# A change to a kernel

A Trainium2 kernel in Tile. Each change is traced through the code before it is run; then its result is given, and at the end why.

## The inputs

From the reference program:

~~~python
D_MODEL = 1024
BATCH = 1
SEQ = 128
DEPTH = 2
DEC_BATCH = 1
DEC_SEQ = 1024
PAST_LEN = 128
GRID_W = 64
N_EVEN = (DEPTH + 1) // 2
N_ODD = DEPTH // 2
CONV_CH = D_MODEL // 2
FOURIER_CH = D_MODEL - CONV_CH
FOURIER_GROUPS = 4
FOURIER_GROUP_CH = FOURIER_CH // FOURIER_GROUPS
SSM_GROUP_CH = 16
SSM_GROUPS = D_MODEL // SSM_GROUP_CH
SSM_STATE = 64
D_FF = ((8 * D_MODEL + 3 * 256 - 1) // (3 * 256)) * 256
N_MOD = 6
RMS_EPS = 1e-6
LAMBDA_RE_MAX = -1e-4
kernel_name = 'bidir_conv_fourier_s5_prefix_dit'
_drawn_inputs = setup_inputs
def setup_inputs(seed: int = 0) -> dict:
    key = jax.random.key(seed)
    ks = jax.random.split(key, 24)
    f32 = jnp.float32
    def nrm(k, shape, s):
        return s * jax.random.normal(k, shape, f32)
    G, P, Hg = SSM_GROUPS, SSM_STATE, SSM_GROUP_CH
    lam_shape = (N_ODD, 2, G, P)
    return {
        'x_prompt': nrm(ks[0], (BATCH, SEQ, D_MODEL), 1.0),
        'x_sample': nrm(ks[1], (DEC_BATCH, DEC_SEQ, D_MODEL), 1.0),
        'state_ssm': nrm(ks[2], (DEC_BATCH, N_ODD, 2, G, P, 2), 0.5),
        'c': nrm(ks[3], (DEC_BATCH, D_MODEL), 1.0),
        'c_ctx': nrm(ks[4], (D_MODEL,), 1.0),
        'w_ada': nrm(ks[5], (DEPTH, D_MODEL, N_MOD * D_MODEL), 0.5 * D_MODEL ** -0.5),
        'b_ada': nrm(ks[6], (DEPTH, N_MOD * D_MODEL), 0.02),
        'norm1_g': 1.0 + nrm(ks[7], (DEPTH, D_MODEL), 0.02),
        'norm2_g': 1.0 + nrm(ks[8], (DEPTH, D_MODEL), 0.02),
        'final_g': 1.0 + nrm(ks[9], (D_MODEL,), 0.02),
        'w_in_mix': nrm(ks[10], (N_EVEN, D_MODEL, 3 * CONV_CH + FOURIER_CH), D_MODEL ** -0.5),
        'w_conv': nrm(ks[11], (N_EVEN, 3, CONV_CH), 3 ** -0.5),
        'w_out_mix': nrm(ks[12], (N_EVEN, CONV_CH + FOURIER_CH, D_MODEL), (CONV_CH + FOURIER_CH) ** -0.5),
        'ssm_lambda_re': -0.5 + nrm(ks[13], lam_shape, 0.01),
        'ssm_lambda_im': math.pi * jnp.arange(P, dtype=f32) + nrm(ks[14], lam_shape, 0.01),
        'ssm_log_step': jax.random.uniform(ks[15], (N_ODD, 2, G), f32, math.log(1e-3), math.log(1e-1)),
        'ssm_b_re': nrm(ks[16], (N_ODD, 2, G, P, Hg), (2 * Hg) ** -0.5),
        'ssm_b_im': nrm(ks[17], (N_ODD, 2, G, P, Hg), (2 * Hg) ** -0.5),
        'ssm_c_re': nrm(ks[18], (N_ODD, 2, G, Hg, P), (2 * P) ** -0.5),
        'ssm_c_im': nrm(ks[19], (N_ODD, 2, G, Hg, P), (2 * P) ** -0.5),
        'ssm_d': nrm(ks[20], (N_ODD, D_MODEL), 1.0),
        'w_glu': nrm(ks[21], (N_ODD, D_MODEL, 2 * D_MODEL), D_MODEL ** -0.5),
        'w_ffn_in': nrm(ks[22], (DEPTH, D_MODEL, 2 * D_FF), D_MODEL ** -0.5),
        'w_ffn_out': nrm(ks[23], (DEPTH, D_FF, D_MODEL), D_FF ** -0.5),
    }
def setup_inputs(seed=0):
    import zlib
    import numpy as np
    out = dict(_drawn_inputs(seed))
    spreads = {}
    factors = {'norm1_g': 2.916,
     'norm2_g': 7.542,
     'final_g': 8.098,
     'ssm_lambda_re': 20.704,
     'ssm_c_re': 21.6,
     'state_ssm': 8.0,
     'ssm_c_im': 8.0}
    for name, (base, spread) in spreads.items():
        noise = np.random.default_rng([zlib.crc32(name.encode()), seed]).standard_normal(out[name].shape)
        drawn = base * np.exp(spread * noise) if base else spread * noise
        out[name] = __import__('jax').numpy.asarray(drawn.astype(out[name].dtype))
    for name, factor in factors.items():
        out[name] = (out[name] * factor).astype(out[name].dtype)
    return out
~~~

## The kernel

This version passes the check below. Parts that the changes do not touch are left out, as marked.

~~~python
import math
from contextlib import ExitStack
import numpy as np
import concourse.bass as bass
import concourse.tile as tile
from concourse import mybir
from concourse.masks import make_identity
from concourse._compat import with_exitstack
F32 = mybir.dt.float32
F32R = mybir.dt.float32r
I32 = mybir.dt.int32
AF = mybir.ActivationFunctionType
OP = mybir.AluOpType
PSUM = bass.MemoryType.PSUM
DRAM = bass.MemoryType.DRAM
D = 1024
NF = D // 128
LAT = 1024
CTX = 128
TOK = LAT + CTX
CW = 384
NCH = TOK // CW
DFF = 2816
NH = DFF // 128
GRID = 64
EPS = 1e-6
T8 = 8
NC_LAT = LAT // T8
NC_CTX = CTX // T8
UW = NC_CTX + 1 + NC_LAT
W = UW + 1
LX = NC_CTX + 1
SLOT = 8 * W
def segs(ch):
    lo, hi = ch * CW, (ch + 1) * CW
    out = []
    if lo < LAT:
        out.append((lo, min(hi, LAT), 0))
    if hi > LAT:
        out.append((max(lo, LAT), hi, 1))
    return out
# ... lines 42 to 49 left out
):
    nc = tc.nc
    V, S, G, PE = nc.vector, nc.scalar, nc.gpsimd, nc.tensor
    uid = [0]
    def nm(p):
        uid[0] += 1
        return f"{p}{uid[0]}"
    const = ctx.enter_context(tc.tile_pool(name="const", bufs=1))
    dram = ctx.enter_context(tc.tile_pool(name="dram", bufs=1, space=DRAM))
    psp = ctx.enter_context(tc.tile_pool(name="psp", bufs=1, space=PSUM))
    wp = ctx.enter_context(tc.tile_pool(name="wp", bufs=2))
    xp = ctx.enter_context(tc.tile_pool(name="xp", bufs=8))
    rqp = ctx.enter_context(tc.tile_pool(name="rqp", bufs=16))
    def bank(p="mm"):
        return psp.tile([128, 512], F32, tag="mm", name=nm(p), bufs=6)
    def aux(p="ax"):
        return psp.tile([128, 512], F32, tag="ax", name=nm(p), bufs=2)
    def xtile(p="x"):
        return xp.tile([128, TOK], F32, tag="x", name=nm(p))
    ident = const.tile([128, 128], F32, name="ident")
    make_identity(nc, ident)
    ones = const.tile([128, 1], F32, name="ones")
    V.memset(ones, 1.0)
    vec_a = const.tile([128, 96], F32, name="vec_a")
    vec_b = const.tile([128, 64], F32, name="vec_b")
    modt = [const.tile([128, 48, 2], F32, name=f"modt{l}") for l in range(2)]
    scale_t = [const.tile([128, 4, 8, 2], F32, name=f"scalet{l}") for l in range(2)]
    cond = const.tile([128, 8, 32], F32, name="cond")
    sel = const.tile([128, 2], F32, name="sel")
    N1, N2, FG, WC = 0, 16, 32, 40
    NVB = 52
    def load_w(src, k0, nk, c0, ncol):
        raw = wp.tile([128, 1024], F32, tag="wraw", name=nm("wraw"))
        r3 = raw[:, :nk * ncol].rearrange("p (k c) -> p k c", k=nk)
        nc.sync.dma_start(r3, src[k0 * 128:(k0 + nk) * 128, c0:c0 + ncol].rearrange("(k p) c -> p k c", p=128))
        hi = wp.tile([128, 1024], F32R, tag="whi", name=nm("whi"))
        lo = wp.tile([128, 1024], F32R, tag="wlo", name=nm("wlo"))
        n = nk * ncol
        S.activation(hi[:, :n], raw[:, :n], AF.Copy)
        V.tensor_sub(lo[:, :n], raw[:, :n], hi[:, :n].bitcast(F32))
        return (hi[:, :n].rearrange("p (k c) -> p k c", k=nk), lo[:, :n].rearrange("p (k c) -> p k c", k=nk))
    def mm3(ps, w, wk, wc, xs, start, stop):
        wh = w[0][:, wk, wc:wc + 128]
        wl = w[1][:, wk, wc:wc + 128]
        PE.matmul(ps, wh, xs[0], start=start, stop=False)
        PE.matmul(ps, wh, xs[1], start=False, stop=False)
        PE.matmul(ps, wl, xs[0], start=False, stop=stop)
    def gemm_tile(w, wc, h, ch):
        ps = bank()
        for k in range(NF):
            mm3(ps[:, :CW], w, k, wc, h[k][ch], k == 0, k == NF - 1)
        return ps[:, :CW]
    class Pools:
        def __init__(self, hp, act, tmp, nt=4, na=24, ns=0):
            self.hp, self.act, self.tmp, self.nt, self.na, self.ns = hp, act, tmp, nt, na, ns
        def a(self, p, dt=F32):
            return self.act.tile([128, CW], dt, tag="a", name=nm(p), bufs=self.na)
        def h(self, p, dt=F32):
            return self.hp.tile([128, CW], dt, tag="h", name=nm(p), bufs=48)
        def s(self, p, dt=F32):
            return self.act.tile([128, CW], dt, tag="s", name=nm(p), bufs=self.ns) if self.ns else self.a(p, dt)
        def t(self, p):
            return self.tmp.tile([128, CW], F32, tag="tmp", name=nm(p), bufs=self.nt)
        def pair(self, p, src, lo_eng=None, alloc=None):
            alloc = alloc or self.h
            hi, lo = alloc(p + "h", F32R), alloc(p + "l", F32R)
            S.activation(hi, src, AF.Copy)
            (lo_eng or V).tensor_sub(lo, src, hi.bitcast(F32))
            return hi, lo
    def rsqrt(v, n):
        i1 = rqp.tile([128, 12], I32, tag="rq", name=nm("rq"))
        i2 = rqp.tile([128, 12], I32, tag="rq", name=nm("rq"))
        a = rqp.tile([128, 12], F32, tag="rq", name=nm("rq"))
        V.tensor_scalar(i1[:, :n], v.bitcast(I32), 1, None, op0=OP.arith_shift_right)
        V.tensor_scalar(i2[:, :n], i1[:, :n], -1.0, 1597463007.0, op0=OP.mult, op1=OP.add)
        y = i2[:, :n].bitcast(F32)
        for _ in range(3):
            V.tensor_mul(a[:, :n], y, y)
            V.scalar_tensor_tensor(a[:, :n], a[:, :n], -0.5, v, op0=OP.mult, op1=OP.mult)
            V.scalar_tensor_tensor(y, a[:, :n], 1.5, y, op0=OP.add, op1=OP.mult)
        return y
    class Norm:
        def __init__(self, alloc):
            self.alloc, self.r, self.sq, self.ssq = alloc, {}, {}, {}
        def add(self, xt, f, ch):
            lo, hi = ch * CW, (ch + 1) * CW
            if f == 0:
                self.ssq[ch] = self.alloc("ssq")
                S.activation(self.ssq[ch], xt[:, lo:hi], AF.Square)
                return
            sq = self.alloc("sq")
            S.activation(sq, xt[:, lo:hi], AF.Square)
            if f < NF - 1:
                G.tensor_add(self.ssq[ch], self.ssq[ch], sq)
            else:
                self.sq[ch] = sq
        def finish(self, ch):
            ps = aux("nst")
            ssq, sq = self.ssq.pop(ch), self.sq.pop(ch)
            for j in range(3):
                for part in (ssq, sq):
                    PE.matmul(ps[:, j:j + 1], part[:, j * 128:(j + 1) * 128], ones, start=part is not sq, stop=part is sq)
            v = rqp.tile([128, 12], F32, tag="rq", name=nm("v"))
            V.tensor_scalar(v[:, :3], ps[:, :3], 1.0 / D, EPS, op0=OP.mult, op1=OP.add)
            self.r[ch] = rsqrt(v[:, :3], 3)
        def scale(self, ch):
            return spread(self.r[ch])
    def spread(r):
        rb = aux("nrb")
        for j in range(3):
            PE.transpose(rb[:, j * 128:(j + 1) * 128], r[:, j:j + 1].to_broadcast([128, 128]), ident)
        return rb
    def modulated(P, rb, ch, xs, l, which, h):
        sc = scale_t[l]
        lo, hi = ch * CW, (ch + 1) * CW
        for f in range(NF):
            t = P.t("t")
            V.tensor_mul(t, xs[f][:, lo:hi], rb[:, :CW])
            for a, b, s in segs(ch):
                S.activation(t[:, a - lo:b - lo], t[:, a - lo:b - lo], AF.Identity,
                             scale=sc[:, which, f, s:s + 1], bias=modt[l][:, 24 * which + f, s:s + 1])
            h[f][ch] = P.pair("h", t, G if f % 2 else V)
    def newh():
        return [[None] * NCH for _ in range(NF)]
    def vectors(P):
        ra = P.t("ra")[:, :128]
        nc.scalar.dma_start(ra[:96], b_ada.rearrange("l (r p) -> (l r) p", p=128))
        pa = aux()
        PE.transpose(pa[:, :96], ra[:96], ident[:96, :96])
        V.tensor_copy(vec_a, pa[:, :96])
        rb = P.t("rb")[:, :128]
        nc.scalar.dma_start(rb[0:8], c.rearrange("o (r p) -> (o r) p", p=128))
        nc.scalar.dma_start(rb[8:16], c_ctx.rearrange("(r p) -> r p", p=128))
        nc.scalar.dma_start(rb[16:32], norm1_g.rearrange("l (r p) -> (l r) p", p=128))
        nc.scalar.dma_start(rb[32:48], norm2_g.rearrange("l (r p) -> (l r) p", p=128))
        nc.scalar.dma_start(rb[48:56], final_g.rearrange("(r p) -> r p", p=128))
        nc.scalar.dma_start(rb[56:68], w_conv.rearrange("o t (r p) -> (o t r) p", p=128))
        pb = aux()
        PE.transpose(pb[:, :68], rb[:68], ident[:68, :68])
        V.tensor_copy(vec_b[:, :NVB], pb[:, 16:68])
        V.memset(cond, 0.0)
        S.activation(cond[:, :, 0:2], pb[:, :16].rearrange("p (s k) -> p k s", s=2), AF.Silu)
        V.memset(sel, 0.0)
        for j in range(4):
            V.tensor_copy(sel[32 * j:32 * j + 2, :], ident[32 * j:32 * j + 2, 32 * j:32 * j + 2])
    def ada_slice(P, l, s, eng=None):
        ps = aux("ada")
        for k in range(8):
            raw = P.s("araw")
            (eng or nc.sync).dma_start(raw, w_ada[l, k * 128:(k + 1) * 128, s * CW:(s + 1) * CW])
            j = k % 4
            PE.matmul(ps[32 * j:32 * j + 32, :CW], cond[:, k, :], raw, start=(k < 4), stop=(k >= 4))
        row = P.t("arow")
        S.activation(row, ps[:, :CW], AF.Copy)
        yield
        po = aux("adat")
        for i in range(3):
            PE.matmul(po[:, 2 * i:2 * i + 2], row[:, 128 * i:128 * i + 128], sel, start=True, stop=True)
        V.tensor_add(modt[l][:, 3 * s:3 * s + 3, :], po[:, :6].rearrange("p (i s) -> p i s", s=2),
                     vec_a[:, 48 * l + 3 * s:48 * l + 3 * s + 3, None].to_broadcast([128, 3, 2]))
    def ada_load(pool, l, s):
        raw = pool.tile([128, 8, 128], F32, tag="araw", name=nm("araw"), bufs=1)
        nc.scalar.dma_start(raw, w_ada[l, :, s * 128:s * 128 + 128].rearrange("(k p) c -> p k c", p=128))
        return raw
    def ada_block(pool, l, s, raw):
        ps = aux("ada")
        for k in range(8):
            j = k % 4
            PE.matmul(ps[32 * j:32 * j + 32, :128], cond[:, k, :], raw[:, k, :], start=(k < 4), stop=(k >= 4))
        row = pool.tile([128, 128], F32, tag="arow", name=nm("arow"), bufs=2)
        S.activation(row, ps[:, :128], AF.Copy)
        yield
        po = aux("adat")
        PE.matmul(po[:, 0:2], row, sel, start=True, stop=True)
        V.tensor_scalar(modt[l][:, s, :], po[:, 0:2], vec_a[:, 48 * l + s:48 * l + s + 1], None, op0=OP.add)
    def ada_scale(l, which):
        V.tensor_scalar(scale_t[l][:, which], modt[l][:, 24 * which + 8:24 * which + 16, :], 1.0, None, op0=OP.add)
        g0 = (N1 if which == 0 else N2) + 8 * l
        V.tensor_mul(scale_t[l][:, which], scale_t[l][:, which],
                     vec_b[:, g0:g0 + 8, None].to_broadcast([128, 8, 2]))
    def gate(l, which, f, s):
        return modt[l][:, 24 * which + 16 + f, s:s + 1]
    sgn_col = const.tile([128, 1], F32, name="sgn_col")
    nc.scalar.dma_start(sgn_col, dft_edge)
    def mixer(P, big, x, h, norm2, hn):
        def bslot(p):
            return big.tile([128, TOK], F32, tag="b", name=nm(p))
        small = P.tmp.tile([128, 256], F32, tag="dsm", name="dsm", bufs=1)
        nc.scalar.dma_start(small, dft_small)
        z = []
        zps = P.tmp.tile([128, 512], F32, tag="zps", name="zps", bufs=1)
        zed = P.tmp.tile([128, 4, 2], F32, tag="zed", name="zed", bufs=1)
        s_l = 1.0 / math.sqrt(LAT * 128)
        def four_in(i):
            w = load_w(w_in_mix[0], 0, NF, 1536 + i * 128, 128)
            ft = bslot("f")
            for ch in range(NCH):
                S.activation(ft[:, ch * CW:(ch + 1) * CW], gemm_tile(w, 0, h, ch), AF.Copy)
            fo = bslot("ff")
            V.tensor_add(fo[:, 1:512], ft[:, 1:512], ft[:, 1023:512:-1])
            V.tensor_copy(fo[:, 0:513:512], ft[:, 0:513:512])
            V.memset(fo[:, 513:514], 0.0)
            V.tensor_sub(fo[:, 514:1025], ft[:, 1:512], ft[:, 1023:512:-1])
            return ft, fo
        def channel_dft(i, ft, fo):
            zt = [P.a("z") for _ in range(3)]
            for g in range(3):
                ps = aux("cd")
                for j in range(3):
                    q = 3 * g + j
                    src = ft[:, LAT:TOK] if q == 8 else fo[:, q * 128 + (q >= 4):q * 128 + 128 + (q >= 4)]
                    PE.matmul(ps[:, j * 128:(j + 1) * 128], src, small[:, 128:256] if 4 <= q < 8 else small[:, 0:128],
                              start=True, stop=True)
                S.activation(zt[g], ps[:, :CW], AF.Copy)
            ps = aux("cd")
            PE.matmul(ps[:, :128], ft[:, LAT:TOK], small[:, 128:256], start=True, stop=True)
            PE.matmul(ps[:, 128:129], small[:, :128], fo[:, 512:513], start=True, stop=True)
            S.activation(zps[:, i * 128:(i + 1) * 128], ps[:, :128], AF.Copy, scale=-1.0)
            S.activation(zed[:, i, 0:1], ps[:, 128:129], AF.Copy, scale=s_l)
            S.activation(zed[:, i, 1:2], ps[:, 128:129], AF.Copy, scale=-s_l)
            z.append([zt[q // 3][:, (q % 3) * 128:(q % 3 + 1) * 128] for q in range(9)])
        def conv_part(i, between):
            wg = load_w(w_in_mix[0], 0, NF, i * 128, 128)
            wv = load_w(w_in_mix[0], 0, NF, 1024 + i * 128, 128)
            qs = []
            for ch in range(NCH):
                gs = P.t("gs")
                S.activation(gs, gemm_tile(wg, 0, h, ch), AF.Copy)
                V.tensor_mul(gs, gs, gemm_tile(wv, 0, h, ch))
                q = P.a("q")
                S.activation(q, gs, AF.Copy, scale=vec_b[:, WC + 4 + i:WC + 5 + i])
                for a, b, s in segs(ch):
                    wd = CTX if s else GRID
                    qv = q[:, a - ch * CW:b - ch * CW].rearrange("p (r w) -> p r w", w=wd)
                    pv = gs[:, a - ch * CW:b - ch * CW].rearrange("p (r w) -> p r w", w=wd)
                    V.scalar_tensor_tensor(qv[:, :, 1:], pv[:, :, :wd - 1], vec_b[:, WC + i:WC + i + 1],
                                           qv[:, :, 1:], op0=OP.mult, op1=OP.add)
                    V.scalar_tensor_tensor(qv[:, :, :wd - 1], pv[:, :, 1:], vec_b[:, WC + 8 + i:WC + 9 + i],
                                           qv[:, :, :wd - 1], op0=OP.mult, op1=OP.add)
                qs.append(q)
            between()
            wo = load_w(w_in_mix[0], 0, NF, 512 + i * 128, 128)
            for ch in range(NCH):
                V.tensor_mul(qs[ch], qs[ch], gemm_tile(wo, 0, h, ch))
            between()
            return qs
        ada = []
        def ada_next():
            if ada:
                next(ada.pop(), None)
            if ns[0] < 16:
                ada.append(ada_slice(P, 0, ns[0], nc.scalar))
                next(ada[0])
                ns[0] += 1
        ns = [6]
# ... lines 305 to 313 left out
        for i in range(1, 4):
            cv.append(conv_part(i, ada_next))
        ada_next()
        ada_scale(0, 1)
        dc = [bslot("dc") for _ in range(4)]
        for half in range(2):
            for m, src in enumerate((dft_cos, dft_sin)):
                nc.scalar.dma_start(dc[2 * m + half][:, :1024].rearrange("p (k c) -> p k c", k=2),
                                    src[half * 256:(half + 1) * 256].rearrange("(k p) c -> p k c", p=128))
        y = newh()
        for i in range(4):
            pc, pn, pp = bank("pc"), bank("pn"), aux("pp")
            for j in range(4):
                PE.matmul(pc, z[i][j], dc[j // 2][:, (j % 2) * 512:(j % 2) * 512 + 512], start=(j == 0), stop=(j == 3))
# ... lines 328 to 335 left out
            for e in range(2):
                S.activation(yf[:, e:512:2], pc[:, e::2], AF.Identity, scale=s_l, bias=zed[:, i, e:e + 1])
            S.activation(yf[:, 512:513], pp[:, 128:129], AF.Identity, scale=s_l, bias=zed[:, i, 0:1])
            V.scalar_tensor_tensor(yf[:, 1023:512:-1], pn[:, 1:], s_l, yf[:, 1:512], op0=OP.mult, op1=OP.add)
            V.scalar_tensor_tensor(yf[:, 0:512], pn, -s_l, yf[:, 0:512], op0=OP.mult, op1=OP.add)
            S.activation(yf[:, LAT:TOK], pp[:, :128], AF.Copy, scale=1.0 / 128)
            for ch in range(NCH):
                y[i][ch] = P.pair("y", cv[i][ch])
            for ch in range(NCH):
                y[4 + i][ch] = P.pair("y", yf[:, ch * CW:(ch + 1) * CW])
        for ch in range(NCH):
            for o in range(NF):
                w = load_w(w_out_mix[0], 0, NF, o * 128, 128)
                update(x, o, ch, gemm_tile(w, 0, y, ch), 0, 0)
                norm2.add(x[o], o, ch)
                if ch and o == 0:
                    norm2.finish(ch - 1)
                if ch and o == 1:
                    modulated(P, norm2.scale(ch - 1), ch - 1, x, 0, 1, hn)
        norm2.finish(NCH - 1)
        modulated(P, norm2.scale(NCH - 1), NCH - 1, x, 0, 1, hn)
    def update(x, o, ch, ps, l, which):
        for a, b, s in segs(ch):
            V.scalar_tensor_tensor(x[o][:, a:b], ps[:, a - ch * CW:b - ch * CW], gate(l, which, o, s),
                                   x[o][:, a:b], op0=OP.mult, op1=OP.add)
    def ffn(P, l, x, h, norm_next, steps=None, nsteps=0, at_end=None, per_chunk=None):
        hid = {}
        done = [0.0, 0.0]
        def pump(work):
            done[0] += work
            while steps is not None and done[1] < nsteps * min(1.0, done[0] / (NH * NCH * 2 * 24 + NH * NF * NCH * 3)):
                done[1] += 1
                next(steps, None)
        def inner(j):
            wg = load_w(w_ffn_in[l], 0, NF, j * 128, 128)
            wu = load_w(w_ffn_in[l], 0, NF, DFF + j * 128, 128)
            hid[j] = []
            for ch in range(NCH):
                sg = P.t("sg")
                S.activation(sg, gemm_tile(wg, 0, h, ch), AF.Silu)
                pump(24)
                V.tensor_mul(sg, sg, gemm_tile(wu, 0, h, ch))
                hid[j].append(P.pair("hid", sg, alloc=P.a))
                pump(24)
# ... lines 380 to 408 left out
    rho = const.tile([128, 64], F32, name="rho")
    e_d = dram.tile([8, 2, 128, 1024], F32, name="e_d")
    f_d = dram.tile([8, 2, 128, 1024], F32, name="f_d")
    t_d = dram.tile([8, 2, 128, 8 * W], F32, name="t_d")
    m_d = dram.tile([8, 16, T8, 8, 128], F32, name="m_d")
    u_d = dram.tile([8, 128, T8, UW], F32, name="u_d")
    yd_d = dram.tile([8, 128, T8, UW], F32, name="yd_d")
    x_d = dram.tile([8, 128, TOK], F32, name="x_d")
    def exp_poly(P, x, n):
        def t(p, dt=F32):
            return P.s(p, dt)[:, :n]
# ... lines 420 to 422 left out
        V.tensor_scalar(k, xc, 1.4426950408889634, 12582912.0, op0=OP.mult, op1=OP.add)
# ... lines 424 to 428 left out
        V.tensor_scalar(p, r, cs[7], None, op0=OP.mult)
# ... lines 430 to 433 left out
        V.tensor_scalar(k, k, 127.0, 8388608.0, op0=OP.add, op1=OP.mult)
        V.tensor_copy(ki, k)
        V.scalar_tensor_tensor(p, p, 1.0, ki.bitcast(F32), op0=OP.add, op1=OP.mult)
        return p
    def sincos(P, a, n):
        def t(p):
            return P.s(p)[:, :n]
# ... lines 441 to 460 left out
        V.tensor_scalar(sn, z, c_s[8], None, op0=OP.mult)
# ... lines 462 to 465 left out
        V.scalar_tensor_tensor(sn, sn, 1.0, r, op0=OP.add, op1=OP.mult)
        V.tensor_scalar(cn, z, c_c[9], None, op0=OP.mult)
# ... lines 468 to 471 left out
        V.tensor_scalar(cn, cn, 1.0, None, op0=OP.add)
        return sn, cn
    def state_layout(dst0, dst1, dup):
        ps = aux("sl")
        PE.transpose(ps[:, :128], dup, ident)
        V.tensor_copy(dst0, ps[0:64, 0:64])
        V.tensor_copy(dst1, ps[64:128, 64:128])
    class Tables:
        def __init__(self, pool):
            def t(n, k):
                return pool.tile([128, k, 64], F32, name=n, bufs=1)
            self.pf = [t("pf0", 10), t("pf1", 10)]
            self.pe = [t("pe0", 8), t("pe1", 8)]
            self.t2 = [t("t20", 8), t("t21", 8)]
            self.w = [t("w0", 1), t("w1", 1)]
        def build(self, P, pool):
            def sm(p, k=1):
                return pool.tile([128, k, 64], F32, tag=p, name=nm(p), bufs=1)
            lam = []
            for i, src in enumerate((ssm_lambda_re, ssm_lambda_im)):
                dup = pool.tile([128, 128], F32, tag="dup", name=nm("dup"), bufs=2)
# ... lines 493 to 562 left out
            yield
    def cmul(dst, a, b, c, d, tmp, op):
        V.tensor_mul(dst, a, b)
        V.tensor_mul(tmp, c, d)
        V.tensor_tensor(dst, dst, tmp, op=op)
    def table_steps(P, pool, tb):
        dcol = pool.tile([64, 32], F32, name="dcol", bufs=1)
        idb = pool.tile([64, 16], F32, name="idb", bufs=1)
# ... lines 571 to 574 left out
        def wt(p):
            return pool.tile([128, CW], F32, tag="wt", name=nm(p), bufs=4)
        def fetch(f):
            raw, nat = [], []
            for i in range(2):
                br = pool.tile([128, 8, 16], F32, tag=f"br{i}", name=nm("br"), bufs=1)
# ... lines 581 to 590 left out
        def prepare(f, raw, nat):
# ... lines 592 to 595 left out
            for i in range(2):
                ctt = pool.tile([128, 8, 16], F32, tag=f"ct{i}", name=nm("ct"), bufs=1)
                S.activation(ctt.rearrange("p g c -> p (g c)"), ps[:, 128 * i:128 * i + 128], AF.Copy)
                ct.append(ctt)
                bb.append(pool.tile([128, 8, 16], F32, tag=f"bb{i}", name=nm("bb"), bufs=1))
# ... lines 601 to 605 left out
        def batch(f, q, ct, bb):
            g0, l0 = 8 * f + 2 * q, 2 * q
            B = [bb[i][:, l0:l0 + 2, :, None].to_broadcast([128, 2, 16, 8]) for i in range(2)]
            C = [ct[i][:, l0:l0 + 2, None, :].to_broadcast([128, 2, 10, 16]) for i in range(2)]
# ... lines 610 to 643 left out
            def level(k):
                n = min(2 ** k, W - 2 ** k)
                o = 2 ** k
                cb = [t2[i][:, :, k:k + 1].to_broadcast([128, 2, n]) for i in range(2)]
                tmp = P.s("tm")[:, :2 * n].rearrange("p (g c) -> p g c", g=2)
                cmul(tt[0][:, :, o:o + n], tt[0][:, :, 0:n], cb[0], tt[1][:, :, 0:n], cb[1], tmp, OP.subtract)
                cmul(tt[1][:, :, o:o + n], tt[1][:, :, 0:n], cb[0], tt[0][:, :, 0:n], cb[1], tmp, OP.add)
# ... lines 651 to 691 left out
        raw, ns, ada = ada_load(pool, 1, 0), 0, []
# ... lines 693 to 709 left out
    class S5In:
        def __init__(self, pool, x, norm):
            self.pool, self.x, self.norm = pool, x, norm
            self.us = [pool.tile([128, SLOT], F32, tag=tag, name=nm("u"), bufs=S5.BUFS[tag])[:, :T8 * UW]
                       .rearrange("p (t c) -> p t c", t=T8) for tag in ("D", "D", "D", "D", "re", "re", "re", "tp")]
            for f in range(NF):
                self.last = G.memset(self.us[f][:, :, NC_CTX:LX], 0.0)
        def chunk(self, ch, then=None):
            lo, hi = ch * CW, (ch + 1) * CW
            rb = self.norm.scale(ch)
            for f in range(NF):
                t = self.pool.tile([128, CW], F32, tag="t", name=nm("t"), bufs=4)
# ... lines 722 to 731 left out
    class S5:
        def __init__(self, pool, x):
            self.pools, self.x = [pool], x
            self.st, self.e, self.tab, self.u, self.m, self.d0, self.zp = {}, {}, {}, {}, {}, {}, {}
            self.smask = pool.tile([128, W], F32, name="smask", bufs=1)
            G.memset(self.smask, 1.0)
            G.memset(self.smask[:, 0:1], 0.0)
            G.memset(self.smask[0:64, LX:LX + 1], 0.0)
            G.memset(self.smask[64:128, NC_LAT + 1:NC_LAT + 2], 0.0)
            for f in range(2):
                self.load_t(f)
            self.decay(0)
        def begin(self, P, pool):
            self.P = P
            self.pools.append(pool)
            self.fin = [P.tmp.tile([128, 64], F32, name=f"fin{i}", bufs=1) for i in range(2)]
            self.fz = [[P.tmp.tile([128, 1024], F32, name=f"fz{d}{i}", bufs=1) for i in range(2)] for d in range(2)]
            self.load_e(0)
        def states(self):
            P = self.P
            self.h0 = [P.tmp.tile([128, 2, 64], F32, name=f"h0{i}", bufs=1) for i in range(2)]
# ... lines 753 to 766 left out
        BUFS = {"U": 3, "T": 4, "d0": 2, "D": 4, "re": 3, "tp": 1, "yz": 4}
        def t(self, tag, p):
            return self.pools[tag in ("U", "yz")].tile([128, SLOT], F32, tag=tag, name=nm(p),
                                                                         bufs=self.BUFS[tag])
        @staticmethod
        def g3(t, w=W):
            return t[:, :8 * w].rearrange("p (g c) -> p g c", g=8)
        def load_e(self, f):
            e = []
            for i in range(2):
                et = wp.tile([128, 1024], F32, tag=("wraw", "whi")[i], name=nm("E"))
                nc.sync.dma_start(et, e_d[f, i])
                e.append(et)
            self.e[f] = e
        def load_t(self, f):
            tt = []
            for i in range(2):
                ttt = self.t("T", "T")
                nc.sync.dma_start(ttt, t_d[f, i])
                tt.append(ttt)
            self.tab[f] = tt
        def load_in(self, f):
            u = self.t("U", "U")
            nc.sync.dma_start(self.g3(u, UW), bass.AP(tensor=u_d.tensor, offset=u_d[f].offset,
                                                      ap=[[UW, 128], [16 * T8 * UW, 8], [1, UW]]))
            self.u[f] = self.g3(u, UW)
        def load_out(self, f):
            m = wp.tile([128, 1024], F32, tag="wlo", name=nm("M"))
            nc.sync.dma_start(m, m_d[f].rearrange("c t g n -> (c t) (g n)"))
            for d in range(2):
                for i in range(2):
                    nc.sync.dma_start(self.fz[d][i][64 * d:64 * d + 64], f_d[f, i, 64 * d:64 * d + 64])
            self.m[f] = m
        def decay(self, f):
            d0 = self.t("d0", "d0")
            for g in range(8):
                S.activation(self.g3(d0)[:, g, :], self.smask, AF.Copy, scale=rho[:, 8 * f + g:8 * f + g + 1])
            self.d0[f] = d0
# ... lines 805 to 822 left out
        def rot(self, tt, a, b, op_re, op_im):
            re, tmp = self.t("re", "re"), self.t("tp", "tp")
            V.tensor_mul(re, tt[0], a)
            V.tensor_mul(tmp, tt[1], b)
            V.tensor_tensor(re, re, tmp, op=op_re)
            V.tensor_mul(b, tt[0], b)
            V.tensor_mul(a, tt[1], a)
            V.tensor_tensor(b, b, a, op=op_im)
            return re, b
        def scan(self, f):
            tt, ds = self.st[f]
            d0 = self.d0.pop(f)
            r = self.rot(tt, ds[0], ds[1], OP.add, OP.subtract)
            for i in range(2):
                V.tensor_tensor_scan(r[i], d0, r[i], 0.0, op0=OP.mult, op1=OP.add)
            z = self.rot(tt, r[0], r[1], OP.subtract, OP.add)
            self.st[f] = z
        def back(self, f):
            z, u3, m = self.st.pop(f), self.u.pop(f), self.m.pop(f)
            yt = self.t("yz", "y")
            for b0, nb in ((0, 3), (3, 3), (6, 2)):
                ps = bank("Y")
                for j in range(nb):
                    g = b0 + j
# ... lines 847 to 862 left out
        def gelu(self, f):
            zt = xtile("z")
            zv = self.g3(self.zp.pop(f), UW)
            S.activation(zt[:, :LAT].rearrange("p (t c) -> p t c", t=T8), zv[:, :, LX:], AF.Gelu_apprx_tanh)
            S.activation(zt[:, LAT:].rearrange("p (t c) -> p t c", t=T8), zv[:, :, :NC_CTX], AF.Gelu_apprx_tanh)
            return zt
        def spill(self, f):
            xs = self.t("yz", "xs")
            for a, b in ((0, LAT), (LAT, TOK)):
                G.tensor_scalar(xs[:, a:b].rearrange("p (t c) -> p t c", t=T8),
                                self.x[f][:, a:b].rearrange("p (c t) -> p t c", t=T8), 1.0, 0.0, op0=OP.mult, op1=OP.add)
            nc.gpsimd.dma_start(x_d[f], xs[:, :TOK])
        def run(self, after):
            z = []
            self.front(0)
            for f in range(NF):
# ... lines 879 to 890 left out
                if f > 1:
                    z.append(self.gelu(f - 2))
                with tc.issue_after(after.ins if hasattr(after, "ins") else after):
                    self.spill(f)
            self.back(NF - 1)
            z += [self.gelu(f) for f in (NF - 2, NF - 1)]
            return z
    def states_out(P, fin):
        st = P.t("st")[0:64, :256].rearrange("g (d p r) -> g d p r", d=2, r=2)
        for i in range(2):
            ps = aux("fin")
            PE.transpose(ps[:64, :128], fin[i], ident)
            V.tensor_copy(st[:, :, :, i], ps[:64, :128].rearrange("g (d p) -> g d p", d=2))
        nc.sync.dma_start(new_state[0, 0].rearrange("d g p r -> g d (p r)"),
                          st.rearrange("g d p r -> g d (p r)"))
    def glu(P, z, x, norm, hn):
        for ch in range(NCH):
            for i in range(NF):
                wg = load_w(w_glu[0], 0, NF, D + i * 128, 128)
                wa = load_w(w_glu[0], 0, NF, i * 128, 128)
                sg = P.t("sg")
                S.activation(sg, gemm_tile(wg, 0, z, ch), AF.Sigmoid)
                pa = gemm_tile(wa, 0, z, ch)
                lo = ch * CW
                for a, b, s in segs(ch):
                    V.scalar_tensor_tensor(sg[:, a - lo:b - lo], pa[:, a - lo:b - lo], gate(1, 0, i, s),
                                           sg[:, a - lo:b - lo], op0=OP.mult, op1=OP.mult)
                V.tensor_add(x[i][:, lo:lo + CW], x[i][:, lo:lo + CW], sg)
                norm.add(x[i], i, ch)
                if ch and i == 0:
                    norm.finish(ch - 1)
                    modulated(P, norm.scale(ch - 1), ch - 1, x, 1, 1, hn)
        norm.finish(NCH - 1)
        modulated(P, norm.scale(NCH - 1), NCH - 1, x, 1, 1, hn)
    def final_out(P, op, norm, x, ch):
        r = norm.r[ch]
        lo = ch * CW
        for half in range(2):
            pss = [bank("fo") for _ in range(3)]
            for q in range(4):
                f = 4 * half + q
                t = P.t("t")
                V.tensor_scalar(t, x[f][:, lo:lo + CW], vec_b[:, FG + f:FG + f + 1], None, op0=OP.mult)
                for j in range(3):
                    PE.transpose(pss[j][:, q * 128:(q + 1) * 128], t[:, j * 128:(j + 1) * 128], ident)
            for j in range(3):
                o = op.tile([128, 512], F32, tag="o", name=nm("o"))
                if j == 1:
                    V.tensor_scalar(o, pss[j], r[:, j:j + 1], None, op0=OP.mult)
                else:
                    S.activation(o, pss[j], AF.Copy, scale=r[:, j:j + 1])
                b = 3 * ch + j
                cs = slice(half * 512, half * 512 + 512)
                if b < 8:
                    nc.sync.dma_start(y_sample[0].rearrange("(c t) d -> t c d", t=T8)[b, :, cs], o)
                else:
                    for t in range(T8):
                        nc.sync.dma_start(y_prompt[0].rearrange("(c t) d -> t c d", t=T8)[t, :, cs],
                                          o[16 * t:16 * t + 16, :])
    x = [xtile() for _ in range(NF)]
    with ExitStack() as right:
        hp = right.enter_context(tc.tile_pool(name="hp", bufs=1, side="right", reuse_waits="tile"))
        with tc.tile_pool(name="act0", bufs=1, reuse_waits="tile") as act, \
                tc.tile_pool(name="tmp0", bufs=2, reuse_waits="tile") as tmp0, tc.tile_pool(name="big0", bufs=5, reuse_waits="tile") as big0:
            P = Pools(hp, act, tmp0, 3)
            vectors(P)
            raws = []
            v9 = rqp.tile([128, 12], F32, tag="rq", name="v9")
            for i in range(9):
                r = [P.a("xr") for _ in range(3)]
                src = x_sample[0, i * 128:(i + 1) * 128, :] if i < 8 else x_prompt[0]
                for q in range(3):
                    n = min(CW, D - q * CW)
                    nc.sync.dma_start(r[q][:, :n], src[:, q * CW:q * CW + n])
                raws.append(r)
            ada = []
            for s in range(6):
                ada.append(ada_slice(P, 0, s))
                next(ada[-1])
                if s:
                    next(ada.pop(0), None)
            for i in range(9):
                sq = big0.tile([128, TOK], F32, tag="b", name=nm("sq"))
                for q in range(3):
                    n = min(CW, D - q * CW)
                    S.activation(sq[:, q * CW:q * CW + n], raws[i][q][:, :n], AF.Square)
                V.tensor_reduce(v9[:, i:i + 1], sq[:, :D], axis=mybir.AxisListType.X, op=OP.add)
            V.tensor_scalar(v9[:, :9], v9[:, :9], 1.0 / D, EPS, op0=OP.mult, op1=OP.add)
            r9 = rsqrt(v9[:, :9], 9)
            for ch in range(NCH):
                for f in range(NF):
                    ps = bank()
                    for j in range(3):
                        PE.transpose(ps[:, j * 128:(j + 1) * 128],
                                     raws[3 * ch + j][f // 3][:, (f % 3) * 128:(f % 3 + 1) * 128], ident)
                    if f % 2:
                        V.tensor_copy(x[f][:, ch * CW:(ch + 1) * CW], ps[:, :CW])
                    else:
                        S.activation(x[f][:, ch * CW:(ch + 1) * CW], ps[:, :CW], AF.Copy)
            next(ada.pop(0), None)
            ada_scale(0, 0)
            h = newh()
            for ch in range(NCH):
                modulated(P, spread(r9[:, 3 * ch:3 * ch + 3]), ch, x, 0, 0, h)
            n2 = Norm(P.a)
            hn = newh()
            mixer(P, big0, x, h, n2, hn)
            h = hn
            if stop_after == "mixer":
                for f in range(NF):
                    nc.sync.dma_start(dbg[f], x[f])
                return
        with tc.tile_pool(name="act1", bufs=1, reuse_waits="tile") as act, \
                tc.tile_pool(name="tmp1", bufs=2, reuse_waits="tile") as tmp1, tc.tile_pool(name="tab", bufs=1, reuse_waits="tile") as tab:
            P = Pools(hp, act, tmp1, 3, 18, 7)
            n3 = Norm(None)
            tb = Tables(tab)
            def fill():
                with tc.tile_pool(name="tb0", bufs=5, reuse_waits="tile") as tb0:
                    yield from tb.build(P, tb0)
                with tc.tile_pool(name="wk", bufs=1, reuse_waits="tile") as wk:
                    g = table_steps(P, wk, tb)
                    yield from g
                    ada_scale(1, 0)
                    ada_scale(1, 1)
                    yield
            s5 = {}
            def at_end():
                right.pop_all().close()
                np3 = left.enter_context(tc.tile_pool(name="np3", bufs=1, reuse_waits="tile"))
                n3.alloc = lambda p: np3.tile([128, CW], F32, tag=p, name=nm(p), bufs=3)
                s5["big"] = right.enter_context(tc.tile_pool(name="big1", bufs=1, side="right", reuse_waits="tile"))
                s5["run"] = S5(s5["big"], x)
                s5["in"] = S5In(s5["big"], x, n3)
            def per_chunk(ch):
                s5["in"].chunk(ch)
            with ExitStack() as left:
                ffn(P, 0, x, h, n3, fill(), 415, at_end, per_chunk)
            if stop_after == "ffn0":
                for f in range(NF):
                    nc.sync.dma_start(dbg[f], x[f])
                return
        with tc.tile_pool(name="big2", bufs=1, reuse_waits="tile") as big2, \
                tc.tile_pool(name="tmp2", bufs=2, reuse_waits="tile") as tmp2:
            P = Pools(None, None, tmp2)
            s5, s5_in = s5["run"], s5["in"]
            s5.begin(P, big2)
            s5_in.chunk(NCH - 1, s5.load_in)
            s5.states()
            z = s5.run(s5_in.last)
            states_out(P, s5.fin)
    with tc.tile_pool(name="hp1", bufs=1, side="right", reuse_waits="tile") as hp, \
            tc.tile_pool(name="act2", bufs=1, reuse_waits="tile") as act, tc.tile_pool(name="tmp3", bufs=2, reuse_waits="tile") as tmp3, \
            tc.tile_pool(name="outp", bufs=6, reuse_waits="tile") as outp:
        P = Pools(hp, act, tmp3)
        zz = newh()
        for f in range(NF):
            zz[f][0] = P.pair("z", z[f][:, :CW])
        x = [xtile() for _ in range(NF)]
        for f in range(NF):
            for ch in (1, 2):
                zz[f][ch] = P.pair("z", z[f][:, ch * CW:(ch + 1) * CW])
            nc.gpsimd.dma_start(x[f], x_d[f])
        n4 = Norm(P.a)
        h = newh()
        glu(P, zz, x, n4, h)
        if stop_after == "glu":
            for f in range(NF):
                nc.sync.dma_start(dbg[f], x[f])
            return
        n5 = Norm(P.a)
        ffn(P, 1, x, h, n5, per_chunk=lambda ch: final_out(P, outp, n5, x, ch))
        final_out(P, outp, n5, x, NCH - 1)
def dft_constants():
    n = np.arange(128)
    ang = 2.0 * np.pi * ((n[:, None] * n[None, :]) % 128) / 128.0
    small = np.concatenate([np.cos(ang), np.sin(ang)], axis=1).astype(np.float32)
    m = np.arange(512)
    ang = 2.0 * np.pi * ((m[:, None] * m[None, :]) % LAT) / float(LAT)
# ... lines 1070 to 1076 left out
_INS = ['x_prompt', 'x_sample', 'state_ssm', 'c', 'c_ctx', 'w_ada', 'b_ada', 'norm1_g', 'norm2_g', 'final_g',
        'w_in_mix', 'w_conv', 'w_out_mix', 'ssm_lambda_re', 'ssm_lambda_im', 'ssm_log_step',
        'ssm_b_re', 'ssm_b_im', 'ssm_c_re', 'ssm_c_im', 'ssm_d', 'w_glu', 'w_ffn_in', 'w_ffn_out']
_OUTS = [('y_prompt', (1, 128, 1024)), ('y_sample', (1, 1024, 1024)), ('new_state', (1, 1, 2, 64, 64, 2))]
def kernel(**inputs):
    import concourse.bacc as _bacc
    from concourse.bass_utils import run_bass_kernel_spmd as _run
    nc = _bacc.Bacc("TRN2", target_bir_lowering=False, num_devices=1)
    arrays, args = {}, {}
    data = [(n, np.ascontiguousarray(inputs[n])) for n in _INS] + list(dft_constants().items())
    for name, a in data:
        arrays[f"in_{name}_dram"] = a
        args[name] = nc.dram_tensor(f"in_{name}_dram", a.shape, mybir.dt.from_np(a.dtype), kind="ExternalInput").ap()
    for name, shape in _OUTS:
        args[name] = nc.dram_tensor(f"out_{name}_dram", shape, F32, kind="ExternalOutput").ap()
    with tile.TileContext(nc) as tc:
        kernel_body(tc, **args)
    r = _run(nc, [arrays], core_ids=[0])
    return tuple(r.results[0][f"out_{name}_dram"] for name, _ in _OUTS)
~~~

## The check

Each version is built for the chip and then run in the instruction-level simulator with its race detector on. The run must end, and the outputs must be finite and agree with the reference within bounds. A version can fail by a data race, a semaphore race, a deadlock, NaN or inf, wrong values, a read of memory that it has not written, or a refusal by the build. The simulator fills memory that was never written with NaN and refuses most reads of bytes that still belong to an earlier tile. Tile gives a tile its slot at its first write; tiles of one tag take their slots in the order in which the code first writes them, while other ready work may be reordered; a deadlock over slots is found when the kernel is built.

## Change 1, to the kernel above

~~~diff
--- before.py
+++ after.py
@@ -211,12 +211,12 @@
         raw = pool.tile([128, 8, 128], F32, tag="araw", name=nm("araw"), bufs=1)
         nc.scalar.dma_start(raw, w_ada[l, :, s * 128:s * 128 + 128].rearrange("(k p) c -> p k c", p=128))
         return raw
-    def ada_block(pool, l, s, raw):
+    def ada_block(pool, l, s, raw, nrow=2):
         ps = aux("ada")
         for k in range(8):
             j = k % 4
             PE.matmul(ps[32 * j:32 * j + 32, :128], cond[:, k, :], raw[:, k, :], start=(k < 4), stop=(k >= 4))
-        row = pool.tile([128, 128], F32, tag="arow", name=nm("arow"), bufs=2)
+        row = pool.tile([128, 128], F32, tag="arow", name=nm("arow"), bufs=nrow)
         S.activation(row, ps[:, :128], AF.Copy)
         yield
         po = aux("adat")
@@ -231,7 +231,65 @@
         return modt[l][:, 24 * which + 16 + f, s:s + 1]
     sgn_col = const.tile([128, 1], F32, name="sgn_col")
     nc.scalar.dma_start(sgn_col, dft_edge)
-    def mixer(P, big, x, h, norm2, hn):
+    def start(P, st, x, h):
+        raws = []
+        for i in range(9):
+            r = st.tile([128, D], F32, tag="xr", name=nm("xr"), bufs=6)
+            nc.sync.dma_start(r, x_sample[0, i * 128:(i + 1) * 128, :] if i < 8 else x_prompt[0])
+            raws.append(r)
+        vectors(P)
+        w = [load_w(w_in_mix[0], 0, NF, 1536 + i * 128, 128) for i in range(2)]
+        v9 = rqp.tile([128, 12], F32, tag="rq", name="v9")
+        for i in range(9):
+            for f0 in (0, 4):
+                ps = bank("xt")
+                for f in range(4):
+                    PE.transpose(ps[:, f * 128:(f + 1) * 128], raws[i][:, (f0 + f) * 128:(f0 + f + 1) * 128], ident)
+                for f in range(4):
+                    dst = x[f0 + f][:, i * 128:(i + 1) * 128]
+                    if f % 2:
+                        V.tensor_copy(dst, ps[:, f * 128:(f + 1) * 128])
+                    else:
+                        S.activation(dst, ps[:, f * 128:(f + 1) * 128], AF.Copy)
+            sq = st.tile([128, D], F32, tag="sq", name=nm("sq"), bufs=2)
+            S.activation(sq, raws[i], AF.Square)
+            V.tensor_reduce(v9[:, i:i + 1], sq, axis=mybir.AxisListType.X, op=OP.add)
+        V.tensor_scalar(v9[:, :9], v9[:, :9], 1.0 / D, EPS, op0=OP.mult, op1=OP.add)
+        r9 = rsqrt(v9[:, :9], 9)
+        rb = st.tile([128, TOK], F32, name="rb")
+        for ch in range(NCH):
+            S.activation(rb[:, ch * CW:(ch + 1) * CW], spread(r9[:, 3 * ch:3 * ch + 3])[:, :CW], AF.Copy)
+        banks = [bank("f") for _ in range(6)]
+        ada = []
+        def block(s):
+            raw = st.tile([128, 8, 128], F32, tag="araw", name=nm("araw"), bufs=4)
+            nc.sync.dma_start(raw, w_ada[0, :, s * 128:s * 128 + 128].rearrange("(k p) c -> p k c", p=128))
+            ada.append(ada_block(st, 0, s, raw, 4))
+            next(ada[-1])
+        def feature(f):
+            for _ in range(2):
+                next(ada.pop(0), None)
+            V.tensor_scalar(scale_t[0][:, 0, f, :], modt[0][:, 8 + f, :], 1.0, vec_b[:, N1 + f:N1 + f + 1],
+                            op0=OP.add, op1=OP.mult)
+            for ch in range(NCH):
+                lo, hi = ch * CW, (ch + 1) * CW
+                t = P.t("t")
+                V.tensor_mul(t, x[f][:, lo:hi], rb[:, lo:hi])
+                for a, b, s in segs(ch):
+                    S.activation(t[:, a - lo:b - lo], t[:, a - lo:b - lo], AF.Identity,
+                                 scale=scale_t[0][:, 0, f, s:s + 1], bias=modt[0][:, f, s:s + 1])
+                h[f][ch] = P.pair("h", t)
+            for i in range(2):
+                for ch in range(NCH):
+                    mm3(banks[3 * i + ch][:, :CW], w[i], f, 0, h[f][ch], f == 0, f == NF - 1)
+        for f in range(NF):
+            block(f)
+            block(8 + f)
+            if f:
+                feature(f - 1)
+        feature(NF - 1)
+        return banks
+    def mixer(P, big, x, h, norm2, hn, first):
         def bslot(p):
             return big.tile([128, TOK], F32, tag="b", name=nm(p))
         small = P.tmp.tile([128, 256], F32, tag="dsm", name="dsm", bufs=1)
@@ -241,10 +299,11 @@
         zed = P.tmp.tile([128, 4, 2], F32, tag="zed", name="zed", bufs=1)
         s_l = 1.0 / math.sqrt(LAT * 128)
         def four_in(i):
-            w = load_w(w_in_mix[0], 0, NF, 1536 + i * 128, 128)
+            w = load_w(w_in_mix[0], 0, NF, 1536 + i * 128, 128) if i > 1 else None
             ft = bslot("f")
             for ch in range(NCH):
-                S.activation(ft[:, ch * CW:(ch + 1) * CW], gemm_tile(w, 0, h, ch), AF.Copy)
+                S.activation(ft[:, ch * CW:(ch + 1) * CW], first[3 * i + ch][:, :CW] if i < 2 else gemm_tile(w, 0, h, ch),
+                             AF.Copy)
             fo = bslot("ff")
             V.tensor_add(fo[:, 1:512], ft[:, 1:512], ft[:, 1023:512:-1])
             V.tensor_copy(fo[:, 0:513:512], ft[:, 0:513:512])
@@ -950,51 +1009,16 @@
     x = [xtile() for _ in range(NF)]
     with ExitStack() as right:
         hp = right.enter_context(tc.tile_pool(name="hp", bufs=1, side="right", reuse_waits="tile"))
+        h = newh()
+        with tc.tile_pool(name="st", bufs=1, reuse_waits="tile") as st:
+            first = start(Pools(hp, None, st), st, x, h)
         with tc.tile_pool(name="act0", bufs=1, reuse_waits="tile") as act, \
-                tc.tile_pool(name="tmp0", bufs=2, reuse_waits="tile") as tmp0, tc.tile_pool(name="big0", bufs=5, reuse_waits="tile") as big0:
+                tc.tile_pool(name="tmp0", bufs=2, reuse_waits="tile") as tmp0, \
+                tc.tile_pool(name="big0", bufs=5, reuse_waits="tile") as big0:
             P = Pools(hp, act, tmp0, 3)
-            vectors(P)
-            raws = []
-            v9 = rqp.tile([128, 12], F32, tag="rq", name="v9")
-            for i in range(9):
-                r = [P.a("xr") for _ in range(3)]
-                src = x_sample[0, i * 128:(i + 1) * 128, :] if i < 8 else x_prompt[0]
-                for q in range(3):
-                    n = min(CW, D - q * CW)
-                    nc.sync.dma_start(r[q][:, :n], src[:, q * CW:q * CW + n])
-                raws.append(r)
-            ada = []
-            for s in range(6):
-                ada.append(ada_slice(P, 0, s))
-                next(ada[-1])
-                if s:
-                    next(ada.pop(0), None)
-            for i in range(9):
-                sq = big0.tile([128, TOK], F32, tag="b", name=nm("sq"))
-                for q in range(3):
-                    n = min(CW, D - q * CW)
-                    S.activation(sq[:, q * CW:q * CW + n], raws[i][q][:, :n], AF.Square)
-                V.tensor_reduce(v9[:, i:i + 1], sq[:, :D], axis=mybir.AxisListType.X, op=OP.add)
-            V.tensor_scalar(v9[:, :9], v9[:, :9], 1.0 / D, EPS, op0=OP.mult, op1=OP.add)
-            r9 = rsqrt(v9[:, :9], 9)
-            for ch in range(NCH):
-                for f in range(NF):
-                    ps = bank()
-                    for j in range(3):
-                        PE.transpose(ps[:, j * 128:(j + 1) * 128],
-                                     raws[3 * ch + j][f // 3][:, (f % 3) * 128:(f % 3 + 1) * 128], ident)
-                    if f % 2:
-                        V.tensor_copy(x[f][:, ch * CW:(ch + 1) * CW], ps[:, :CW])
-                    else:
-                        S.activation(x[f][:, ch * CW:(ch + 1) * CW], ps[:, :CW], AF.Copy)
-            next(ada.pop(0), None)
-            ada_scale(0, 0)
-            h = newh()
-            for ch in range(NCH):
-                modulated(P, spread(r9[:, 3 * ch:3 * ch + 3]), ch, x, 0, 0, h)
             n2 = Norm(P.a)
             hn = newh()
-            mixer(P, big0, x, h, n2, hn)
+            mixer(P, big0, x, h, n2, hn, first)
             h = hn
             if stop_after == "mixer":
                 for f in range(NF):
~~~

### Trace

1. The diff, in order.
 - `ada_block` gains `nrow=2`, the `bufs` of tag "arow".
 - New `start(P, st, x, h)`: tags "xr" (6), "sq" (2), "araw" (4), "arow" (4), "tmp" (4) and `rb` in pool st; 18 "xt" banks and six held banks of tag "mm"; blocks of `modt[0]`, columns of `scale_t[0][:, 0]`, tiles `h[f][ch]`.
 - `mixer` gains `first`; `four_in` takes its projection for i < 2 from those banks and loads weights only for i > 1.
 - In the body, pool st encloses `start` before act0 opens. Removed: the loads, squares and transposes, six `ada_slice` calls (s = 0 to 5), `ada_scale(0, 0)`, and the three `modulated` calls.

2. `nrow`: the other callers, in `table_steps`, keep the default 2. `start` passes 4. Trips: block(0), block(8), block(1), block(9) leave four generators pending, so four rows live; `feature(0)` pops two before block(2) writes the fifth row. Four slots suffice. Each "ada" aux tile is released by the copy into `row`, before the yield, so the two aux banks rotate.

3. Input loads. Could six "xr" slots for nine tiles jam the sync queue? The seventh DMA waits for raws[0], whose readers are eight transposes and one Square. These need `ident`, "xt" banks and "sq". None needs the `load_w` or ada DMAs queued behind on sync. The PE work of `vectors` placed before them needs only scalar-queue DMAs. raws[1] and raws[2] follow alike, so no cycle.

4. Transposes. For i = 0, f0 = 0, four 128-column transposes fill 512 fp32, exactly one bank. The destinations are `x[0..3][:, 0:128]`. For i = 8, f0 = 4, they are `x[4..7][:, 1024:1152]`, the context part. All nine column blocks of all eight features get written. Reads of `ps` by V and S come after the transposes; Tile serializes two engines in one bank. These transposes accumulate nothing, so the flag clearing of neighbouring columns is harmless.

5. Statistics. `sq` is [128, 1024], `v9` columns 0 to 8 are all written before the scale and `rsqrt`. `rb` gets three ranges of 384 columns, 1152 in all, before `feature` reads it. SBUF and PSUM operands are on S and V, which both reach PSUM.

6. Six held banks. `banks` has six tiles of tag "mm" with six slots, so no other "mm" tile may be first written until one is read out. Inside `start` nothing asks for one after the 18 "xt" tiles. In `mixer`, `four_in(0)` reads first[0..2] and `four_in(1)` reads first[3..5]. Their call lines lie within the omitted 305 to 313, unchanged; a bank request after `four_in(0)` would already find three free slots. Only a request before that could jam, and this cannot be settled from the printed text.

7. Accumulation. For bank 3*i+ch the first matmul has f == 0, `start=True`; seven features add to it; at f == 7 the last has `stop=True`. The Trainium skill's PSUM page says that `first_mm` clears the whole bank on the quadrants written; each bank holds one group of 384 columns, so interleaving six groups over six banks loses nothing. The two weight pairs occupy both slots of whi and wlo, and no `load_w` comes before feature 7 has used them.

8. Modulation operands. `feature(f)` pops block f (shift) and block 8+f (scale), then computes (modt + 1) * vec_b[N1+f]. `vec_b[:, :52]` was copied from pb columns 16 to 67, so columns 0 to 7 are norm1_g of layer 0. The shape [128, 2] with a [128, 1] scalar pointer is legal. The bias is `modt[0][:, f, s]`, just written. All 24 pairs of h take 48 slots of tag "h", which has 48.

9. Space. Pool st in bytes per partition: 24576 xr + 8192 sq + 16384 araw + 2048 arow + 6144 tmp + 4608 rb = 61952. The pools it replaces at that point hold at least 36864 + 23040 + 4608 + 1024 + 2048 = 67584. The peak does not grow.

10. Removed block: who else used what it wrote? The removed `ada_slice(P, 0, s)` wrote `modt[l][:, 3 * s:3 * s + 3, :]`, so s = 0 to 5 covered blocks 0 to 17. `start` calls `block(f)` and `block(8 + f)` for f = 0 to 7, covering blocks 0 to 15 only. Who now writes 16 and 17?

11. In `mixer`, `ns = [6]` is context that the diff does not touch. `ada_next` makes `ada_slice(P, 0, ns[0], nc.scalar)` for ns[0] = 6 to 15. Trip 6 writes blocks 18, 19, 20; trip 7 writes 21, 22, 23; the last, 15, writes 45, 46, 47. Block 16 or 17 would come only from slice 5, which is gone. The omitted lines 305 to 313 are not in the diff; the passing version had no need to write these blocks there, since slice 5 did so, and the printed increment only goes upward.

12. Are they read? `gate(l, which, f, s)` returns `modt[l][:, 24 * which + 16 + f, s:s + 1]`. With l = 0, which = 0: f = 0 reads block 16, f = 1 reads block 17, f = 2 reads 18. `update(x, o, ch, gemm_tile(w, 0, y, ch), 0, 0)` reads them at ch = 0, o = 0, then o = 1. `modt[0]` is a const tile of [128, 48, 2] with no memset and no other tile's data beneath it, so its columns 32 to 35 hold the fill value.

13. Consequence. The fill is NaN. `scalar_tensor_tensor` computes ps * NaN + x and puts NaN in `x[0][:, 0:384]`. `norm2.add` squares it, the ones-matmul sums it over features, and r becomes NaN or meaningless for every token of the chunk; the residual x[0] itself stays NaN for the rest of the run. It happens on every schedule, because no instruction writes these columns.

14. Weighing. The loads, held banks, space, accumulation and scales hold up on the printed lines. The possible bank jam in step 6 depends on unseen order and is unlikely. The certain fault is the lost layer-0 gate blocks 16 and 17. The memory belongs to the live `modt` tile, so it is not another tile's data; the missing write is expected to surface as NaN from the fill at the first `update`, with the never-written read as its cause. The forecast is a failure by NaN.

Verdict before the run: it produces NaN or inf (chance of passing: 4 in 100).

### Result

The version read memory that it had not written, or went out of bounds.

~~~text
RuntimeError: Attempt to read data for sbuf tensor modt0_81 (id: 10) accessed memory that's uninitialized
~~~

## Trying a fix

Steps 10 to 12 found it. The unwritten bytes of `modt0_81` are gate blocks 16 and 17 of `modt[0]`, first read by `update`. Removing slice 5 set it off. `start` can write both; lowering `ns` would use one more `ada_next` call, which the left-out lines may not supply.

~~~diff
--- before.py
+++ after.py
@@ -289,4 +289,8 @@
                 feature(f - 1)
         feature(NF - 1)
+        for s in (16, 17):
+            block(s)
+        while ada:
+            next(ada.pop(0), None)
         return banks
     def mixer(P, big, x, h, norm2, hn, first):
~~~

Blocks 0 to 17 now come from `start` and 18 to 47 from slices 6 to 15, so every gate column is written before `update`. The added blocks use the existing "araw" and "arow" slots and the two "ax" banks, and ask for none of the six held "mm" banks. Pool st keeps its 61952 bytes. What remains is a second fault behind the first, in the mixer's later part or in left-out lines; a pass is likely. Chance of passing: 88 in 100.

The patched version passed the check.

The run confirms that the patched version passes the check; it was not run on a chip. The patch cures the fault, since the two missing blocks are computed and no part of the change is given up. No other printed place needs mending. Two remarks in the try, that lowering `ns` would need one more `ada_next` call and that slices 6 to 15 all finish, rest partly on left-out lines, so they are partly guesses.

## Why change 1 failed

The rule comes from the stated check: a version can fail by a read of memory that it has not written. Before the change, two writers met without a gap: the slices 0 to 5 in the body ended at block 17, and `ns = [6]` in `mixer` took over at block 18.

The result on a chip would be wrong too: by the code, the mixer output for features 0 and 1 would be scaled by leftover SBUF contents. This was not run on a chip.

The trace in hindsight. Steps 10 to 12 decided the case, and they hold.

The form of the failure was wrong in steps 13 and 14. Step 13 says it "puts NaN in `x[0][:, 0:384]`" and step 14 "expected to surface as NaN"; in fact the simulator stopped at the read of the tile, before any NaN value was reported.

The sums recount: 61952 and 67584 bytes in step 9, 24 pairs in 48 slots in step 8, four live rows in step 2. Step 6 rested on left-out lines 305 to 313; the patched version keeps the same six held banks and was built and run, so that doubt about a slot deadlock closes.

To carry over. When a change replaces the calls that fill part of a shared table but keeps a later loop's start index, list the blocks each writer covers and check that they meet, then check the gap against every reader.
